# A change to a kernel

A Trainium2 kernel in raw Bass. Each change is traced through the code before it is run; then its result is given, and at the end why.

## The inputs

From the reference program:

~~~python
D_MODEL = 1024
BATCH = 1
SEQ = 512
DEPTH = 4
N_MIXERS = 4
EPS = 1e-6
CONV_WIDTH = 1024
CONV_K = 3
FOX_HEADS = 8
FOX_HEAD_DIM = 128
FOX_WIDTH = FOX_HEADS * FOX_HEAD_DIM
Q_BLOCK = 128
GDN_HEADS = 8
GDN_HEAD_DIM = 128
GDN_WIDTH = GDN_HEADS * GDN_HEAD_DIM
GDN_CONV_K = 4
GDN_CHUNK = 64
SWA_HEADS = 16
SWA_KV_HEADS = 4
SWA_GROUP = SWA_HEADS // SWA_KV_HEADS
SWA_HEAD_DIM = 64
SWA_WIDTH = SWA_HEADS * SWA_HEAD_DIM
SWA_KV_WIDTH = SWA_KV_HEADS * SWA_HEAD_DIM
WINDOW = 128
ROPE_THETA = 10000.0
N_CONV_LAYERS = (DEPTH + 3) // 4
N_FOX_LAYERS = (DEPTH + 2) // 4
N_GDN_LAYERS = (DEPTH + 1) // 4
N_SWA_LAYERS = DEPTH // 4
DEPTH_2 = 1
N_MEM = 256
SB_HEADS = 8
SB_HEAD_DIM = 64
SB_WIDTH = SB_HEADS * SB_HEAD_DIM
ML_HEADS = 4
ML_HEAD_DIM = 128
ML_WIDTH = ML_HEADS * ML_HEAD_DIM
ML_CONV = 4
ML_CHUNK = 128
XA_HEADS = 4
XA_HEAD_DIM = 128
XA_WIDTH = XA_HEADS * XA_HEAD_DIM
N_BRANCH = 3
D_FF = 2816
FF_CONV = 3
IN_TOTAL = sum(IN_SIZES)
_drawn_inputs = setup_inputs
def setup_inputs(seed=0):
    out = dict(first_inputs(seed))
    for name, value in second_inputs(seed + 1).items():
        if name != "x":
            out[name + "_2"] = value
    return out
def setup_inputs(seed=0):
    import zlib
    import numpy as np
    out = dict(_drawn_inputs(seed))
    spreads = {}
    factors = {'swa_sinks': 8.0,
     'g_mix_2': 4.313,
     'ml_conv_b_2': 64.0,
     'ml_b_i_2': 200.0,
     'ml_g_out_2': 34.358,
     'g_mem_2': 8.0,
     'xa_g_q_2': 8.0,
     'xa_g_k_2': 8.0,
     'g_ffn_2': 13.55,
     'ff_conv_b_2': 27.482}
    for name, (base, spread) in spreads.items():
        noise = np.random.default_rng([zlib.crc32(name.encode()), seed]).standard_normal(out[name].shape)
        drawn = base * np.exp(spread * noise) if base else spread * noise
        out[name] = __import__('jax').numpy.asarray(drawn.astype(out[name].dtype))
    for name, factor in factors.items():
        out[name] = (out[name] * factor).astype(out[name].dtype)
    return out
~~~

## The kernel

This version passes the check below. Parts that the changes do not touch are left out, as marked.

~~~python
from contextlib import ExitStack
import numpy as np
import concourse.bass as bass
from concourse import mybir
P = 128
T = 512
D = 1024
NT = T // P
ND = D // P
MEM = 256
FOX_H = GDN_H = 8
ML_H = XA_H = 4
# ... lines 13 to 21 left out
def stream():
# ... lines 23 to 40 left out
    tile("gdn_w_gates", 0, ND, 2 * GDN_H, "xw2")
    for h in range(GDN_H):
        for part in range(4):
            tile("gdn_w_in", part * GDN_H + h, ND, P, "xw2")
# ... lines 45 to 124 left out
def block_program(nc, a, out):
# ... lines 126 to 128 left out
    with ExitStack() as ctx:
# ... lines 130 to 132 left out
        def s(name):
            if name not in sems:
                sems[name] = ctx.enter_context(nc.semaphore(name))
            return sems[name]
# ... lines 137 to 154 left out
        ps_att = ctx.enter_context(nc.psum_tensor("ps_att", [P, 4, T], f32))
# ... lines 156 to 183 left out
        def blk(ap, i, n=1):
            return ap[:, i * P:(i + n) * P]
# ... lines 186 to 192 left out
        gdn_rows = nc.dram_tensor("gdn_rows", (GDN_H, T), f32, kind="Internal").ap()
        rstd_mem = sb("rstd_mem", [P, MEM])
        gate_w = sb("gate_w", [P, ND, 2 * GDN_H])
        OFF = [0, 512, 1024, 896]
        W4 = 1280
        A = carve()
        conv = dict(c=A(T), u=A(2 + T), t=A(T), b=A(T), z=A(T), s=A(T))
        angle = dict(pos=arena[:, 8 * T:9 * T], ang=arena[:, 9 * T:10 * T], kk=arena[:, 10 * T:11 * T])
        A = carve()
        fox = dict(q=A(2, T), k=A(2, T), v=A(2, T), z=A(2, T), L=A(NT, T), PT=A(NT, T), cb=A(T), vt=A(NT, P),
                   c=A(T), ab=A(T), r1=A(T), ones=A(T), st=A(3, NT))
        A = carve()
        gdn = dict(q=A(2, T), k=A(2, T), v=A(2, T), z=A(2, T), qd=A(2, T), DT=A(T), LT=A(T), Tm=A(T), U=A(T),
                   QK=A(T), eG=A(2, T), kd=A(T), beta=A(T), g=A(T), u=A(3 + T), t=A(T), n=A(T),
                   S=A(P), cols=A(4, NT, 8), ea=A(1), kss=A(NT), kr=A(NT), kroot=A(NT), kc=A(2, NT))
        gdn.update(el=gdn["qd"][:, 0, :], eg=gdn["qd"][:, 1, :], r1=gdn["DT"], r2=gdn["LT"], r3=gdn["kd"], ones=gdn["QK"],
                   nwT=gdn["LT"], vn=gdn["Tm"], X=[None] + [spare[:, i, :] for i in range(6)], Uc=spare[:, 0, NT * HD:], kbg=spare[:, 6, :], vb=spare[:, 7, :])
        mem_sq = arena[:, 14 * T:14 * T + ND * MEM]
        A = carve()
        swa = dict(k=A(4, T), v=A(2, T), q=A(T), qr=A(T), z=A(3, T), cos=arena[:, ARENA - T:ARENA], L=[A(NT, 2 * P) for _ in range(3)],
                   PT=A(2, 2 * NT - 1, P), st=A(8, NT))
        swa["L"].append(sq[:, 1:3, :].rearrange("p a (b c) -> p (a b) c", b=2))
        A = carve()
        mk = A(2 * ND, MEM)
# ... lines 217 to 219 left out
        A = carve()
        A(2 * XA_H * MEM)
        ml = dict(q=A(2, T), k=A(2, T), v=A(T), o=A(2, T), u=A(3 + T), t=A(T), m=A(T), nm=A(T), M=A(T), em=A(T),
                  rn=A(T), den=A(T), t2=A(T), ST=A(W4), vt=A(NT, P), gc=A(NT, 4), sums=A(T))
        ml.update(g=ml["t2"], ones=ml["rn"], r1=ml["den"])
        A = carve()
        A(2 * XA_H * MEM)
        sbk = dict(q=A(2, T), k=A(2, T), v=A(T), vt=A(NT, P), spare=A(T))
        sbk["vt"] = [sbk["vt"], sbk["spare"].rearrange("p (a b) -> p a b", a=NT)]
        Q_AT = {3: 0, 2: T, 0: T + 3 * P, 1: 2 * T}
        room = [A(W4) for _ in range(5)]
# ... lines 231 to 235 left out
        sbk["qk"] = [sbk["q"], sbk["k"]]
        A = carve()
        A(2 * XA_H * MEM)
        xa = dict(q=A(4, T), L=A(NT, MEM), PT=A(2, T), n=A(T), st=A(3, NT))
        xa["sq"] = [xa["PT"][:, 1, :], sq[:, 1, :], sq[:, 2, :], sq[:, 0, :]]
        mg = dict(m=A(ND, T), sg=A(2, T), t=A(T))
        A = carve()
        A(8 * T)
        ff = dict(v=A(2 + T), g=A(2 + T), tv=A(T), tg=A(2, T), s=A(2, T))
        A = carve()
        A(2 * XA_H * MEM)
        sq2 = A(3, T)
# ... lines 248 to 278 left out
        GDN_FILL = {"tok": 4, "squares": 4, "A": 0, "U0": 3}
        LEVEL_FILL = (0, 2, 2, 1, 1, 2, 1)
        LAST_FILL = sum(GDN_FILL.values())
# ... lines 282 to 316 left out
        def _(pool):
            pool.memset(v_tmp[:, 0:P], 1.0 / D).then_inc(s("mean_set"), 1)
            for n, (w, i, k0, kc, c, _, _, _, _, t) in enumerate(UNITS):
# ... lines 320 to 324 left out
                elif ASIDE.get(n) == "gdn_w_out":
                    pool.wait_ge(s("gdn_T"), 5 * (GDN_H - 2) + 4)
                elif ASIDE.get(n) == "swa_w_out":
                    pool.wait_ge(s("sm_scores"), SCORES["swa"] + 4 * (ND - 2))
                elif n >= SPLIT:
# ... lines 330 to 332 left out
        def _(dve):
# ... lines 334 to 347 left out
            def subtract(n):
# ... lines 349 to 358 left out
                elif ASIDE.get(n) == "swa_w_out":
# ... lines 360 to 406 left out
            def residual(tiles, norm, beside=None, together=0):
# ... lines 408 to 413 left out
                for m in range(ND):
                    if m >= together:
                        added(m)
                    elif m != 1:
# ... lines 418 to 502 left out
            for r in range(FOX_H + 1):
# ... lines 504 to 508 left out
                if h >= 0:
                    st = F["st"]
                    dve.wait_ge(s("fox_cb"), 16 * (h + 1))
                    for i in range(NT):
# ... lines 513 to 516 left out
                        step(tt(blk(F["L"][:, i, :], i), blk(F["L"][:, i, :], i), mat("causal_add"), add))
# ... lines 518 to 564 left out
            def gdn_tile(r, part):
# ... lines 566 to 577 left out
                if n and r == 0:
                    dve.wait_ge(s("gdn_silu"), n)
# ... lines 580 to 596 left out
            gate_rows(tile_of("gdn_w_gates", 0), "gdn_w_gates", F["r2"][R8, :], GDN_H, False)
# ... lines 598 to 608 left out
            for c in range(NT):
                dve.tensor_tensor_scan(blk(F["g"][R8, :], c), blk(F["ones"][R8, :], c), blk(F["r2"][R8, :], c), 0.0, mult, add).then_inc(s("gdn_cumsum"), 1)
# ... lines 611 to 633 left out
            def gdn_decay(h):
                if h == 0:
                    gdn_columns()
                dve.wait_ge(s("gdn_G"), 16 * (h + 1))
                for c in range(NT):
                    stt(blk(F["DT"], c), blk(F["eG"][:, h % 2, :], c), F["cols"][:, 3, c, h:h + 1], mat("before"), add, mn).then_inc(s("gdn_diff"), 1)
                dve.wait_ge(s("gdn_diff"), NT * (h + 1))
            def gdn_head(h, fill, more):
                q_ = F["q"][:, h % 2, :]
                if h:
                    gdn_out_squares(h - 1)
                gdn_decay(h)
                if h:
                    gdn_gate(h - 1)
                fill(GDN_FILL["tok"])
                dve.wait_ge(s("gdn_tok"), 2 * h + 1)
                dve.wait_ge(s("gdn_kss"), h + 1)
                step(tt(chunks(F["kbg"])[:, 1:, :], chunks(ps_att[:, 1, :])[:, 1:, :], wide(F["cols"][:, 1, 1:, h]), mult))
                dve.wait_ge(s("gdn_kroot"), h + 1)
                step(tt(F["kc"], F["cols"][:, 0:3:2, :, h], F["kr"].unsqueeze(1).to_broadcast([P, 2, NT]), mult))
                tt(chunks(F["kd"])[:, 0:NT - 1, :], chunks(ps_att[:, 1, :])[:, 0:NT - 1, :], wide(F["kc"][:, 1, 0:NT - 1]), mult).then_inc(s("gdn_kd"), 1)
                dve.wait_ge(s("gdn_tok"), 2 * h + 2)
                tt(chunks(F["vb"]), chunks(ps_att[:, 2, :]), wide(F["kroot"]), mult).then_inc(s("gdn_vb"), 1)
                dve.wait_ge(s("gdn_decay"), h + 1)
                step(tt(chunks(F["DT"]), chunks(F["DT"]), wide(F["kc"][:, 0, :]), mult))
                dve.wait_ge(s("gdn_vb"), h + 1)
                if h == GDN_H - 1:
                    weights(tile_of("gdn_w_out", 0))
                fill(GDN_FILL["squares"])
                fill(GDN_FILL["A"])
                dve.wait_ge(s("gdn_A"), 2 * h + 1)
                step(tt(F["LT"], ps_att[:, 0, :], F["DT"], mult))
                if h == 0:
                    step(dve.memset(chunks(F["U"])[HD:, :, 0:HD], 0.0))
                U0 = chunks(F["Uc"])
                for top in (0, HD):
                    step(tt(U0[top:top + HD], chunks(F["LT"])[top:top + HD, :, top:top + HD], over_chunks(mat("pairs0_ident")[top:top + HD, 0:HD], HD), mult))
                step(tt(U0, U0, over_chunks(mat("pairs0_ident")[:, HD:]), add))
                dve.transpose(F["Tm"][:, 0:NT * HD], F["Uc"]).then_inc(s("gdn_T0"), 1)
                dve.wait_ge(s("gdn_A"), 2 * h + 2)
                tt(F["QK"], ps_att[:, 1, :], F["DT"], mult).then_inc(s("gdn_QK"), 1)
                if h == GDN_H - 1:
                    weights(tile_of("gdn_w_out", 1))
                fill(2)
                fill(2, held=True)
                for l in range(1, 7):
                    d = 1 << l
                    part = lambda ap: ap[:, 0:NT * HD].rearrange("p (b two d) -> p b two d", two=2, d=d)[:, :, 0, :]
                    dve.wait_ge(s("gdn_XT"), 6 * h + l)
                    if l < 6:
                        sign = mat("pairs1234")[:, (l - 1) * HD // 2:l * HD // 2] if l < 5 else mat("pairs5")[:, 0:HD // 2]
                        tt(part(F["X"][l]).rearrange("p (c b) d -> p c b d", c=NT), ps_att[:, 2, 0:P].rearrange("p (c b d) -> p c b d", c=NT, d=d),
                           over_chunks(sign).rearrange("p c (b d) -> p c b d", d=d), mult).then_inc(s("gdn_X"), 1)
                    else:
                        ts(F["X"][l][HD:, 0:NT * HD], ps_att[HD:, 2, 0:NT * HD], -1.0, mult).then_inc(s("gdn_X"), 1)
                    dve.wait_ge(s("gdn_X"), 6 * h + l)
                    if l == 1:
                        more(1)
                    else:
                        fill(1)
                    if l < 6:
                        dve.wait_ge(s("gdn_TX"), 5 * h + l)
                        tt(part(F["Tm"]), part(F["Tm"]), ps_att[:, 1, 0:P].rearrange("p (b d) -> p b d", d=d), add).then_inc(s("gdn_T"), 1)
                        dve.wait_ge(s("gdn_T"), 5 * h + l)
                        if l == 3:
                            dve.wait_ge(s("gdn_eG"), h + 1)
                            dve.wait_ge(s("gdn_silu"), 3 * h + 1)
                            step(tt(F["qd"][:, h % 2, P:], q_[:, P:], F["eG"][:, h % 2, P:], mult))
                        if l == 4 and 0 < h < GDN_H - 1:
                            gdn_out_scale(h - 1)
                        if l == 1 and h == GDN_H - 1:
                            gdn_out_scale(h - 1)
                        if l == 2 and h == GDN_H - 1:
                            step(dve.tensor_copy(y_hi[:, h - 1, :], v_tmp[:]))
                        if l == 4 and h == GDN_H - 1:
                            tt(y_lo[:, h - 1, :], v_tmp[:], y_hi[:, h - 1, :].bitcast(f32), sub).then_inc(s("y_ready"), 1)
                            dve.wait_ge(s("y_ready"), made("y_ready"))
                    if l == 1:
                        more(1)
                        fill(1)
                    fill(LEVEL_FILL[l], held=l == 1)
# ... lines 715 to 721 stand in the diff
                    if c < NT - 1:
                        dve.wait_ge(s("gdn_S"), (NT - 1) * h + c + 1)
                        if c == 0:
                            dve.tensor_copy(F["S"], ps_aux[:, 0:P]).then_inc(s("gdn_state"), 1)
                        else:
                            stt(F["S"], F["S"], F["eG"][:, h % 2, (c + 1) * P - 1:(c + 1) * P], ps_aux[:, 0:P], mult, add).then_inc(s("gdn_state"), 1)
                        dve.wait_ge(s("gdn_state"), made("gdn_state"))
                    fill(1)
            def gdn_out_squares(h):
                dve.wait_ge(s("gdn_osq"), h + 1)
                tt(sq[:, 0, :], sq[:, 0, :], sq[:, 1, :], add).then_inc(s("gdn_osum"), 1)
            def gdn_gate(h):
                dve.wait_ge(s("z_silu"), h + 17)
                dve.wait_ge(s("gdn_osq"), h + 1)
                stt(v_tmp[:], ps_att[:, 0, :], col("gdn_norm_w"), F["z"][:, h % 2, :], mult, mult).then_inc(s("gdn_o"), 1)
                dve.wait_ge(s("gdn_o"), h + 1)
            def gdn_out_scale(h):
                dve.wait_ge(s("gdn_rno"), h + 1)
                tt(v_tmp[:], v_tmp[:], sq[:, 2, :], mult).then_inc(s("gdn_on"), 1)
                dve.wait_ge(s("gdn_on"), made("gdn_on"))
            pieces = iter(())
            for r in range(GDN_H + 1):
                done = 0 if r else 3 * ND
                def fill(n, held=False):
                    nonlocal done, pieces
                    for _ in range(n):
                        if r < GDN_H and done < 4 * ND:
                            if done % ND == ND - 1:
                                for _ in pieces:
                                    pass
                                pieces = gdn_tile(r, done // ND)
                        done += 1
                        if not held:
                            next(pieces, None)
                def more(n):
                    for _ in range(n):
                        next(pieces, None)
                if r:
                    gdn_head(r - 1, fill, more)
                while done < 4 * ND:
                    fill(1)
                for _ in pieces:
                    pass
            gdn_out_squares(GDN_H - 1)
            gdn_gate(GDN_H - 1)
            gdn_out_scale(GDN_H - 1)
            split(v_tmp[:], y_hi[:, GDN_H - 1, :], y_lo[:, GDN_H - 1, :], "y_ready")
            def mem_normed(m):
                dve.wait_ge(s("mem_hi"), m + 1)
                stt(memv[1][:, m, :], memx[:, m, :], col("g_mem_2", m), memv[0][:, m, :].bitcast(f32), mult, sub).then_inc(s("mem_ready"), 1)
            residual([tile_of("gdn_w_out", m) for m in range(ND)], 3, mem_normed, BANKS)
            F = swa
            for L in F["L"]:
                step(dve.memset(L[:, 0, 0:P], 0.0))
            dve.wait_ge(s("rstd_ready"), 4)
            dve.wait_ge(s("swa_sin"), 2)
            for kt in range(2):
                kx, half = F["z"][:, 1 + kt, :], HD // 2
                evac(tile_of("swa_w_in", 8 + kt), kx)
                for to in range(0, P, half):
                    src = slice(to ^ half, (to ^ half) + half)
                    last = stt(F["qr"][to:to + half, :], kx[src, :], 1.0 if to & half else -1.0, F["sin"][src, :], mult, mult)
                step(last)
                step(tt(kx, kx, F["cos"], mult))
                tt(kx, kx, F["qr"], add).then_inc(s("swa_k"), 1)
                dve.wait_ge(s("swa_k"), made("swa_k"))
            for vt in range(2):
                if vt:
                    dve.wait_ge(s("v_turned"), VT["swa"] + vt)
                evac(tile_of("swa_w_in", 10 + vt), F["q"])
            step(tt(F["cos"], F["cos"], rstd[:], mult))
            step(tt(F["sin"], F["sin"], rstd[:], mult))
            dve.wait_ge(s("v_turned"), VT["swa"] + 2)
            def swa_query(j):
                ps, freed = take(tile_of("swa_w_in", j))
                dve.wait_ge(s("swa_raw"), j + 1)
                tt(F["q"], ps, F["cos"], mult).then_inc(s(freed), 1)
                dve.wait_ge(s(freed), reads(tile_of("swa_w_in", j)))
            def swa_rope(j):
                step(tt(F["qr"], F["qr"], F["sin"], mult))
# ... lines 802 to 869 left out
            for m in range(ND):
                if m >= BANKS:
                    swa_added(m)
                elif m != 1:
# ... lines 874 to 941 left out
            def sb_tile(part, j, ahead=True):
                evac(tile_of("w_sb", part * 4 + j), sbk["v"] if part == 2 else sbk["qk"][part][:, j % 2, :], ahead=ahead)
# ... lines 944 to 950 left out
            for r in range(ML_H + 1):
                h = r - 1
                for part in range(4):
# ... lines 954 to 991 left out
                    if r < ML_H:
# ... lines 993 to 1003 left out
                        elif part == 2:
# ... lines 1005 to 1009 left out
                    elif part == 0:
# ... lines 1011 to 1116 left out
        def _(act):
# ... lines 1118 to 1140 left out
            def square(k, m):
# ... lines 1142 to 1145 left out
                elif m == ND - 1:
                    act.wait_ge(s("sq_joined"), 1)
                elif m > 2:
# ... lines 1149 to 1243 left out
            def gdn_tile(r, part):
# ... lines 1245 to 1247 left out
                def tap():
                    t, n, j = tile_of("gdn_w_in", part * 8 + r), 3 * r + part, part * 8 + r
                    act.wait_ge(bank_read(t), reads(t))
                    act.wait_ge(s("gdn_silu"), n)
# ... lines 1252 to 1261 left out
                activation(dst, F["t"], ACT.Silu).then_inc(s("gdn_silu"), 1)
# ... lines 1263 to 1273 left out
            for c in range(NT):
                activation(blk(F["el"][R8, :], c), blk(F["g"][R8, :], c), ACT.Exp, scale=-1.0, bias=F["g"][R8, (c + 1) * P - 1:(c + 1) * P]).then_inc(s("gdn_eg"), 1)
# ... lines 1276 to 1280 left out
            def gdn_decay(h):
# ... lines 1282 to 1285 left out
                if h < GDN_H - 1:
                    act.wait_ge(s("gdn_state"), (NT - 1) * h)
                    gdn_rows_G(h + 1)
            def gdn_key_norms(h):
                use(ACT.Exp)
                act.wait_ge(s("gdn_tok"), 2 * h + 1)
                for c in range(NT):
                    last = activation(blk(F["n"], c), blk(ps_att[:, 1, :], c), ACT.Square, accum_out=F["kss"][:, c:c + 1])
# ... lines 1294 to 1298 left out
            def gdn_head(h, fill):
                gdn_key_norms(h)
                gdn_decay(h)
                fill(GDN_FILL["tok"])
                if h:
                    gdn_rms(h - 1)
                act.wait_ge(s("gdn_silu"), 3 * h + 1)
                activation(sq[:, 1, :], F["q"][:, h % 2, :], ACT.Square, scale=EPS ** 0.5 * P)
                fill(GDN_FILL["squares"])
# ... lines 1308 to 1311 left out
                fill(GDN_FILL["A"])
                fill(GDN_FILL["U0"])
# ... lines 1314 to 1330 left out
                activation(F["nwT"][:, P:], ps_att[:, 2, P:], ACT.Copy, scale=-1.0).then_inc(s("gdn_nw"), 1)
# ... lines 1332 to 1334 left out
                if h < GDN_H - 1:
# ... lines 1336 to 1345 left out
            for r in range(GDN_H + 1):
                done = 0 if r else 3 * ND
                def fill(n):
                    nonlocal done, pieces
                    for _ in range(n):
                        if r < GDN_H and done < 4 * ND:
                            if done % ND == ND - 1:
                                for _ in pieces:
                                    pass
                                pieces = gdn_tile(r, done // ND)
                        done += 1
                        next(pieces, None)
# ... lines 1358 to 1365 left out
            gdn_rms(GDN_H - 1)
# ... lines 1367 to 1593 left out
        def _(pe):
# ... lines 1595 to 1601 left out
            def project(chunks):
                for _ in range(chunks):
# ... lines 1604 to 1622 left out
                    elif operand == "mem":
# ... lines 1624 to 1639 left out
            def three_one(k, j):
                n = at[0] + j
                weight, i, _, kc, c, operand, tokens, first, last, t = UNITS[n]
                if k == 0:
                    need("w_split", n + 1)
                    if t == FOURTH:
                        pe.wait_ge(s("gdn_U"), 7 * GDN_H)
# ... lines 1647 to 1677 left out
            def tr(o, i, n=P):
                return pe.transpose(o, i, mat("ident")[0:n, 0:n])
# ... lines 1680 to 1697 left out
                pe.matmul(ps_lin[:, t, :], wh, xw_lo[:, k, :], start=False, stop=False)
                last = pe.matmul(ps_lin[:, t, :], wl, xw_hi[:, k, :], start=False, stop=k == ND - 1)
                if k == ND - 1:
                    last.then_inc(s("unit_done"), 1)
            for k in range(ND + 4):
                for t in range(BANKS):
                    if 0 <= k - 2 * t < ND:
                        first_tile(t, k - 2 * t)
                if k < JOINED:
                    square_sum(k)
                if k == ND - 2:
                    joined_squares()
            at[:] = (BANKS, 0)
            tile(4 * ND - BANKS)
            tile(ND)
            pe.wait_ge(s("mats_in"), 16)
            tile()
            project(ND // 2)
            sum_squares(1)
            tile()
            F = fox
            for r in range(FOX_H + 1):
                h = r - 1
                b = h % 2
                if 0 < r < FOX_H:
                    tile()
                if h >= 0:
                    pe.wait_ge(bank_read(tile_of("fox_w_in", h)), reads(tile_of("fox_w_in", h)))
                    pe.wait_ge(bank_read(tile_of("fox_w_in", 8 + h)), reads(tile_of("fox_w_in", 8 + h)))
                    pe.wait_ge(s("fox_pt_dve"), 2 * h)
                    pe.wait_ge(s("fox_pt_act"), 2 * h)
                    for i in range(NT):
                        (mm_last if i == NT - 1 else mm)(ps_att[:, i, 0:(i + 1) * P], blk(F["q"][:, b, :], i), F["k"][:, b, 0:(i + 1) * P]).then_inc(s("sm_scores"), 1)
                if r < FOX_H:
                    tile()
                else:
                    three(0, 1)
                if h >= 0:
                    pe.wait_ge(bank_read(tile_of("fox_w_in", 16 + h)), reads(tile_of("fox_w_in", 16 + h)))
                    pe.wait_ge(*aux("v_out", h + 1))
                    for i in range(NT):
                        last = tr(blk(ps_aux, i), blk(F["v"][:, b, :], i))
                        if i == NT - 1:
                            last.then_inc(s("v_turned"), 1)
                if r < FOX_H:
                    tile()
                else:
                    three(1, 4)
                if h >= 0:
                    pe.wait_ge(s("fox_scored"), NT * (h + 1))
                    for j in range(NT):
                        for i in range(j, NT):
                            pe.wait_ge(s("sm_p"), NT * h + i + 1)
                            last = tr(blk(ps_att[:, j, :], i), blk(F["L"][:, i, :], j))
                            if i == NT - 1:
                                last.then_inc(s("sm_turned"), 1)
                if r < FOX_H:
                    tile()
                else:
                    three(4, 5)
                if h >= 0:
                    pe.wait_ge(*aux("head_out", h + 1))
                    for j in range(NT):
                        pe.wait_ge(s("fox_pt_act" if j % 2 else "fox_pt_dve"), 2 * h + j // 2 + 1)
                        last = mm(ps_aux[:, j * P:], F["vt"][:, j, :], F["PT"][:, j, j * P:], j == 0, j == NT - 1)
                        if j == NT - 1:
                            last.then_inc(s("sm_out"), 1)
            three(5, ND)
            tile(ND - BANKS)
            tile()
            F = gdn
            def gdn_columns():
                pe.wait_ge(s("rows_ready"), 2)
                pe.wait_ge(*aux("columns", 1))
                for i, name in enumerate(("beta", "eg", "el", "r2")):
                    for c in range(NT):
                        last = tr(ps_aux[:, (i * NT + c) * 8:(i * NT + c + 1) * 8], blk(F[name][0:8, :], c), n=8)
                        if i == 3 and c == NT - 1:
                            last.then_inc(s("rows_turned"), 1)
            def four(o, l, r, start=True, stop=True):
# ... lines 1778 to 1805 stand in the diff
                pe.wait_ge(s("gdn_kd"), h + 1)
                four(Y, lambda c: blk(k_, c), lambda c: blk(q_, c)).then_inc(s("gdn_A"), 1)
                fill(GDN_FILL["U0"])
                pe.wait_ge(s("gdn_vb"), h + 1)
                fill(1)
                for l in range(1, 7):
                    d = 1 << l
                    n = HD // 2 if l < 5 else HD
                    tiles = [(c, slice(b, b + n), b, b % HD) for c in range(NT) for b in range(0, P, n)]
                    half = lambda ap, at, i: ap[:, at:at + HD].rearrange("p (b two d) -> p b two d", two=2, d=d)[:, :, i, :]
                    to = lambda ap, c: ap[:, c * HD // 2:(c + 1) * HD // 2].rearrange("p (b d) -> p b d", d=d)
                    if l == 1:
                        pe.wait_ge(s("gdn_T0"), h + 1)
                    else:
                        pe.wait_ge(s("gdn_T"), 5 * h + l - 1)
                    if l < 6:
                        for c, rows, b, off in tiles:
                            last = mm(to(Z[rows], c), F["LT"][rows, c * P + b:c * P + b + n], half(F["Tm"][rows], c * HD, 0))
                    else:
                        for c in range(NT):
                            last = mm(Z[HD:, c * HD:(c + 1) * HD], F["LT"][0:HD, c * P + HD:(c + 1) * P], F["Tm"][0:HD, c * HD:(c + 1) * HD])
                    last.then_inc(s("gdn_XT"), 1)
                    fill(1)
                    if l == 1:
                        pe.wait_ge(s("gdn_QK"), h + 1)
                    else:
                        pe.wait_ge(s("gdn_U"), 7 * h + l - 1)
                    pe.wait_ge(s("gdn_X"), 6 * h + l)
                    if l < 6:
                        for c, rows, b, off in tiles:
                            last = mm(to(Y[rows], c), F["Uc"][rows, c * HD + off:c * HD + off + n], half(F["X"][l][rows], c * HD, 0))
                        last.then_inc(s("gdn_TX"), 1)
                        for c, rows, b, off in tiles:
                            last = mm(to(V[rows], c), F["X"][l][rows, c * HD + off:c * HD + off + n], half(F["Uc"][rows], c * HD, 1))
                    else:
                        for c in range(NT):
                            last = mm(V[0:HD, c * HD:(c + 1) * HD], F["X"][l][HD:, c * HD:(c + 1) * HD], F["Uc"][HD:, c * HD:(c + 1) * HD])
# ... lines 1843 to 1854 stand in the diff
                        pe.wait_ge(s("gdn_state"), (NT - 1) * h + c)
                        mm(blk(W[c], c), blk(F["nwT"], c), F["S"], False, True).then_inc(s("gdn_vn"), 1)
# ... lines 1857 to 1864 stand in the diff
                        mm(ps_aux[:, 0:P], blk(F["kd"], c), blk(F["vn"], c)).then_inc(s("gdn_S"), 1)
                    last = mm(blk(X, c), blk(F["vn"], c), blk(F["QK"], c), not c, True)
                    if c == NT - 1:
                        last.then_inc(s("gdn_out"), 1)
                    else:
                        if c == 0:
                            mm(blk(Y, 1), blk(F["U"], 1), blk(F["vb"], 1), True, False)
                        fill(1)
            def gdn_squares(h):
                pe.wait_ge(*aux("gdn_rno", h + 1))
                pe.wait_ge(s("gdn_osum"), h + 1)
                mm_last(ps_aux[:], mat("mean_h"), sq[:, 0, :]).then_inc(s("gdn_oss"), 1)
            for r in range(GDN_H + 1):
                done = [0]
                def fill(n, r=r, done=done):
                    for _ in range(n):
                        if r < GDN_H and done[0] < 4 * ND:
                            project(1)
                        if r == GDN_H and done[0] in LAST_PIECE:
                            three_one(*LAST_PIECE[done[0]])
                        done[0] += 1
                if r:
                    gdn_head(r - 1, fill)
                else:
                    fill(2)
                    sum_squares(2)
                    fill(4 * ND - 2)
                fill(max(0, 4 * ND - done[0]))
            three_one(1, BANKS)
            gdn_squares(GDN_H - 1)
            for j in range(BANKS):
                three_one(6, j)
            three_one(2, BANKS)
            for j in range(BANKS):
                three_one(7, j)
            for k in range(3, ND):
                three_one(k, BANKS)
            at[:] = (at[0] + BANKS + 1, 0)
            tile(ND - 3 - BANKS)
            pe.wait_ge(*aux("rstd_mem", 1))
            pe.wait_ge(s("mem_sq"), 4)
            for m in range(ND):
                last = mm(ps_aux[:, 0:MEM], mat("mean_d"), mem_sq[:, m * MEM:(m + 1) * MEM], m == 0, m == ND - 1)
            last.then_inc(s("mem_ss"), 1)
            tile(3)
            sum_squares(3)
            tile()
            F = swa
            tile(2)
            for vt in range(2):
                project(2 if vt == 0 else 3)
                pe.wait_ge(bank_read(tile_of("swa_w_in", 10 + vt)), reads(tile_of("swa_w_in", 10 + vt)))
                pe.wait_ge(*aux("swa_v", vt + 1))
                for i in range(NT):
                    last = tr(blk(ps_aux, i), blk(F["q"], i))
                    if i == NT - 1:
                        last.then_inc(s("v_turned"), 1)
            tile(2)
            def swa_scores(j):
                pe.wait_ge(s("swa_q"), j + 1)
                if j:
                    pe.wait_ge(s("swa_pt"), 4 * (j - 1))
                else:
                    pe.wait_ge(s("swa_kdup"), 2)
                    pe.wait_ge(s("gdn_o"), GDN_H)
                    pe.wait_ge(s("gdn_nw"), GDN_H)
                for i in range(NT):
                    lo = max(0, i - 1)
                    for half in range(2):
                        d = slice(half * HD, (half + 1) * HD)
                        last = mm(ps_att[:, 2 * half + i // 2, SWA_BASE[i]:SWA_BASE[i] + (i + 1 - lo) * P],
                                  blk(F["q"][d, :], i), F["k"][d, j // 2, lo * P:(i + 1) * P])
                        if i % 2:
                            last.then_inc(s("sm_scores"), 1)
            def swa_turn(j, more):
                pe.wait_ge(s("sm_max"), SM["swa"] + min(2 * j + 4, 2 * ND))
                for half in range(2):
                    if half:
                        pe.wait_ge(s("swa_p1"), j + 1)
                    else:
                        pe.wait_ge(s("sm_p"), SCALED["swa"] + j + 1)
                    for i in range(NT):
                        ps, base = ps_att[:, 2 * half + i // 2, :], SWA_BASE[i]
                        for part in range(0 if i else 1, 2):
                            last = tr(ps[:, base:base + P], F["L"][2 * half + j % 2][:, i, part * P:(part + 1) * P])
# ... lines 1950 to 1998 left out
            for i in range(2 * XA_H):
                last = tr(blk(ps_att[:, 2 + i // 4, :], i % 4), blk(mem_v[:, i // 2, :], i % 2))
# ... lines 2001 to 2005 left out
            for j in range(NT):
                last = tr(ps_aux[:, j * 4:(j + 1) * 4], blk(F["g"][0:4, :], j), n=4)
                if j == NT - 1:
                    last.then_inc(s("rows_turned"), 1)
            def sb_scores(j):
                pe.wait_ge(bank_read(tile_of("w_sb", j)), reads(tile_of("w_sb", j)))
                pe.wait_ge(bank_read(tile_of("w_sb", 4 + j)), reads(tile_of("w_sb", 4 + j)))
                for i in (3, 2, 0, 1):
                    for half in range(2):
# ... lines 2015 to 2022 left out
                        ins = mm(o, blk(sbk["q"][d, j % 2, :], i), sbk["k"][d, j % 2, 0:(i + 1) * P])
                        if i != 2:
                            ins.then_inc(s("sb_z"), 1)
            for r in range(ML_H + 1):
                h = r - 1
                b = h % 2
                for part in range(4):
                    if h >= 0:
                        if part == 0:
# ... lines 2032 to 2036 left out
                            for j in range(NT):
                                mm(ps_att[:, j, j * P:], blk(F["k"][:, b, :], j), F["q"][:, b, j * P:]).then_inc(s("ml_scores"), 1)
                        if part == 1:
                            pe.wait_ge(bank_read(tile_of("w_ml", 2 * ML_H + h)), reads(tile_of("w_ml", 2 * ML_H + h)))
                            pe.wait_ge(*aux("v_out", FOX_H + h + 1))
                            for j in range(NT):
                                last = tr(blk(ps_aux, j), blk(F["v"], j))
# ... lines 2044 to 2064 left out
            def sb_weights(n, scored):
# ... lines 2066 to 2068 left out
                for b in (2, 0, 3, 1):
                    for i in range(b, NT):
                        at = OFF[b] + (i - b) * P
                        last = tr(ps_att[:, at // T, at % T:at % T + P], blk(F["L"][n % 4][:, Q_AT[i]:], b))
# ... lines 2073 to 2081 left out
            def sb_turn(j):
                pe.wait_ge(bank_read(tile_of("w_sb", 8 + j)), reads(tile_of("w_sb", 8 + j)))
                pe.wait_ge(*aux("sb_v", j + 1))
                for i in range(NT):
                    last = tr(blk(ps_aux, i), blk(F["v"], i))
# ... lines 2087 to 2118 left out
            for h in range(XA_H):
                pe.wait_ge(s("xa_q"), h + 1)
                for i in range(NT):
                    last = mm(ps_att[:, i // 2, (i % 2) * MEM:(i % 2 + 1) * MEM], blk(F["q"][:, h, :], i), mem_k[:, h, :])
# ... lines 2123 to 2129 left out
                for b in range(2):
                    for i in range(NT):
                        last = tr(blk(ps_att[:, 2 + b, :], i), F["L"][:, i, b * P:(b + 1) * P])
# ... lines 2133 to 2136 left out
                for b in range(2):
                    last = (mm_last if b else mm)(ps_aux[:], blk(mem_v[:, h, :], b), F["PT"][:, b, :], not b, bool(b))
# ... lines 2139 to 2150 left out
def kernel(**inputs):
# ... lines 2152 to 2156 left out
    arrays = {
# ... lines 2158 to 2165 left out
        "gdn_w_gates": weight_tiles(gdn[:, 4096:], 2 * GDN_H),
# ... lines 2167 to 2180 left out
~~~

## The check

Each version is built for the chip and then run in the instruction-level simulator with its race detector on. The run must end, and the outputs must be finite and agree with the reference within bounds. A version can fail by a data race, a semaphore race, a deadlock, NaN or inf, wrong values, a read of memory that it has not written, or a refusal by the build. The simulator fills memory that was never written with NaN and refuses most reads of bytes that still belong to an earlier tile. The race detector takes semaphore waits and drains, with what follows from them, as order. Queue order serves between TensorE's matmuls and transposes, except in the row-tile case below; on another engine it does not order a compute instruction's write after an earlier compute instruction's read, whatever the distance. It also counts as data races, when nothing orders them, two engines on one PSUM bank and 32-partition quadrant, reads included; two matmuls from different row tiles of one tiling mode into one bank and quadrant; and two Pool instructions in which different Q7 cores both read or both write the same 16 partitions, the cores being counted from each operand's start partition. A wait on an engine's compute instruction covers its earlier compute instructions. Most reads of SBUF or PSUM bytes last written under another tensor's name are refused, padding included.

## Change 1, to the kernel above

~~~diff
--- before.py
+++ after.py
@@ -715,7 +715,7 @@
                 fill(1)
                 for c in range(NT):
                     dve.wait_ge(s("gdn_vn"), NT * h + c + 1)
-                    dve.tensor_copy(blk(F["vn"], c), blk(ps_att[:, 2 if c == 2 else 1, :], c)).then_inc(s("gdn_vn_out"), 1)
+                    dve.tensor_copy(blk(F["vn"], c), blk(ps_att[:, (1, 1, 2, 3)[c], :], c)).then_inc(s("gdn_vn_out"), 1)
                     dve.wait_ge(s("gdn_vn_out"), made("gdn_vn_out"))
                     if c == 0 and 0 < h < GDN_H - 1:
                         split(v_tmp[:], y_hi[:, h - 1, :], y_lo[:, h - 1, :], "y_ready")
@@ -1778,28 +1778,31 @@
                 for c in range(NT):
                     last = mm(blk(o, c), l(c), r(c), start, stop)
                 return last
+            def gdn_keys(h):
+                pe.wait_ge(s("gdn_silu"), 3 * h + 2)
+                for c in range(NT):
+                    last = tr(blk(ps_att[:, 1, :], c), blk(F["k"][:, h % 2, :], c))
+                last.then_inc(s("gdn_tok"), 1)
+            def gdn_values(h):
+                pe.wait_ge(s("gdn_silu"), 3 * h + 3)
+                for c in range(NT):
+                    last = tr(blk(ps_att[:, 2, :], c), blk(F["v"][:, h % 2, :], c))
+                last.then_inc(s("gdn_tok"), 1)
             def gdn_head(h, fill):
-                q_, k_, v_ = (F[n][:, h % 2, :] for n in "qkv")
+                q_, k_ = (F[n][:, h % 2, :] for n in "qk")
                 X, Y, Z, V = (ps_att[:, i, :] for i in range(4))
                 B = lambda name: (lambda c: blk(F[name], c))
                 fill(1)
-                pe.wait_ge(s("gdn_vn_out"), NT * h)
-                pe.wait_ge(s("gdn_silu"), 3 * h + 2)
-                for c in range(NT):
-                    last = tr(blk(Y, c), blk(k_, c))
-                last.then_inc(s("gdn_tok"), 1)
+                if h == 0:
+                    gdn_keys(0)
                 fill(GDN_FILL["tok"] - 1)
                 if h == 0:
                     gdn_columns()
-                pe.wait_ge(s("gdn_nw"), h)
-                pe.wait_ge(s("gdn_silu"), 3 * h + 3)
-                for c in range(NT):
-                    last = tr(blk(Z, c), blk(v_, c))
-                last.then_inc(s("gdn_tok"), 1)
+                    gdn_values(0)
+                fill(GDN_FILL["squares"])
+                fill(GDN_FILL["A"])
                 if h:
                     gdn_squares(h - 1)
-                fill(GDN_FILL["squares"])
-                fill(GDN_FILL["A"])
                 pe.wait_ge(s("gdn_osq"), h)
                 pe.wait_ge(s("gdn_o"), h)
                 four(X, lambda c: blk(k_, c), lambda c: blk(k_, c)).then_inc(s("gdn_A"), 1)
@@ -1843,12 +1846,13 @@
                     last.then_inc(s("gdn_XU"), 1)
                     fill(LEVEL_FILL[l])
                 pe.wait_ge(s("gdn_U"), 7 * h + 7)
-                W = (Y, Y, Z, Y)
+                W = (Y, Y, Z, V)
                 mm(blk(Y, 0), blk(F["U"], 0), blk(F["vb"], 0)).then_inc(s("gdn_vn"), 1)
                 for c in range(1, NT):
                     last = mm(blk(Z, c), blk(F["kbg"], c), blk(F["U"], c))
                 last.then_inc(s("gdn_w"), 1)
-                fill(1)
+                if h == GDN_H - 1:
+                    fill(1)
                 for c in range(NT):
                     if c:
                         pe.wait_ge(s("gdn_nw"), h + 1)
@@ -1857,8 +1861,11 @@
                         mm(blk(X, c), F["S"], blk(F["qd"][:, h % 2, :], c), True, False)
                     if 0 < c < NT - 1:
                         mm(blk(W[c + 1], c + 1), blk(F["U"], c + 1), blk(F["vb"], c + 1), True, False)
-                    if c == NT - 1:
+                    if c == NT - 1 and h == GDN_H - 1:
                         fill(1)
+                    elif c == NT - 1:
+                        gdn_keys(h + 1)
+                        gdn_values(h + 1)
                     pe.wait_ge(s("gdn_vn_out"), NT * h + c + 1)
                     if c < NT - 1:
                         pe.wait_ge(*aux("gdn_state", (NT - 1) * h + c + 1))
~~~

### Trace

1. Hunks, in order.
 - DVE vn copy: the bank for c = 0..3 goes from (1,1,2,1) to (1,1,2,3).
 - PE: `gdn_keys` (bank 1) and `gdn_values` (bank 2) are split out. Only h == 0 calls them at the head's start. Waits `gdn_vn_out` NT*h and `gdn_nw` h are removed. `gdn_squares(h - 1)` moves behind the 4 "squares" fills.
 - W becomes (Y, Y, Z, V), so c = 3 uses ps_att bank 3. One fill is kept only for the last head.
 - At c = 3, earlier heads run keys/values of h + 1, and the last head still runs `fill(1)`.

2. Do writer and reader agree on the bank? PE writes `W[c]` in banks 1,1,2,3 and DVE reads `(1, 1, 2, 3)[c]`. They agree on all four trips. The 4-byte PSUM read is legal for VectorE.

3. Is bank 1 free when `gdn_keys(h + 1)` writes it? Its readers in head h are the kbg and kd products and ACT's key norm squares, all behind PE's `gdn_kd` wait, the QK product, covered by `gdn_QK`, the Tm additions, covered by the `gdn_T` wait at l = 6, and the vn copies c = 0 and 1. Trip c = 2 waits for `gdn_vn_out` 4h+3 before trip 3 starts. That closes it without the removed 4h+4 wait, since copy 3 no longer reads bank 1.

4. Is bank 2 free for `gdn_values(h + 1)`? ACT's nwT read is covered by `pe.wait_ge(s("gdn_nw"), h + 1)` at c >= 1. DVE's copy 2 is covered by 4h+3. Both are satisfied before c = 3 writes.

5. Can the earlier `gdn_tok` let DVE overwrite something PE still reads? kbg (spare 6) was read by the w matmuls, kd by the S matmul of c = 2 at the latest, and vb by the c + 1 = 3 matmul of trip 2. All are PE instructions before the transposes, and the wait on the transpose covers them. QK, Tm/vn and LT/nwT are rewritten only after a `gdn_A` wait, which PE issues after the c = 3 matmuls. ACT's kss rewrite follows `gdn_tok`, which follows DVE's copy 2. These close.

6. Can the silu waits deadlock? PE fills in head h: 1+3+4+0+3+1 = 12, levels 6+9 = 15, total 27, then c = 0,1,2 make 30. The q, k and v units need 24 chunks, so `gdn_silu` 3(h+1)+3 has its projections. DVE has made 31 fills before copy 3. The v pieces begin at the 24th, and the z pieces are made only at the 32nd, after copy 3 and after v is drained. The z chunks 31 and 32 follow on PE through `fill(max(0, 4 * ND - done[0]))`. ACT's end of head (lines 1336 to 1345) is left out. Whether v's silu precedes a wait on `gdn_out` there cannot be seen; the printed lines give no cycle.

7. Does moving `gdn_squares` block anyone? ACT waits in `gdn_rms(h - 1)` before its own fills 5 to 8. In heads 1 to 6 PE's fills 1 to 8 are one unit, and the previous round's pieces were drained. ps_aux use keeps its order: squares, then S. DVE needs nothing from squares before `gdn_A`. No cycle appears.

8. First head: with h = 0 the dropped waits had value 0. Keys come after `fill(1)`, and values after `gdn_columns`, as before. Last head, h = 7: no keys or values for head 8. Its fills are 27, 28, then four, making 32.

9. Who else uses bank 3 around the chain? Within a head, V is read by ACT for U. `pe.wait_ge(s("gdn_U"), 7 * h + 7)` closes that. At c = 2, `mm(blk(W[c + 1], c + 1), ..., True, False)` starts a group in bank 3, block 3. At c = 3 the nwT matmul with start False adds to it. In heads 0 to 6 PE meanwhile writes only ps_lin, ps_aux, X, and banks 1 and 2. That holds.

10. In head 7 the fills are `three_one(*LAST_PIECE[done[0]])`. `three_one` has `if t == FOURTH: pe.wait_ge(s("gdn_U"), 7 * GDN_H)`. Which memory is FOURTH? Its definition is left out. PSUM has 8 banks; ps_att holds 4 and ps_aux one [P, T] fp32 bank, leaving three for ps_lin. The only condition on FOURTH is that head 7's U reads are over, and those are the reads of V. Banks 0, 1 and 2 are all used by the chain after gdn_U 56. FOURTH is therefore taken to be ps_att bank 3.

11. When is its first piece issued? After the head come `three_one(1, BANKS)`, later `(2, BANKS)` and `(3.., BANKS)`. No printed call makes (0, BANKS), so it is in LAST_PIECE. With its gdn_U 56 wait it belongs at a fill index from 26 to 31; the exact index is left out.

12. Take index 31, the fill at c = 3. PE issues the nwT matmul into bank 3 with `.then_inc(s("gdn_vn"), 1)`, the X matmul, then `fill(1)`, and only then waits for `gdn_vn_out` 32. The piece writes all of bank 3 while DVE's copy 3, released by gdn_vn 32, reads bank 3 block 3. Nothing orders the two. The PSUM page says engines on one bank and quadrant must be kept apart. Before the change copy 3 read bank 1, and this was harmless.

13. Take an index from 26 to 29. The piece writes its k = 0 partial sum, then trip 2's start matmul clears the bank's has_written bits and overwrites block 3. `three_one(1, BANKS)` then overwrites instead of adding, giving wrong values on a chip. At index 30 the piece overwrites block 3 between U·vb and the nwT addition, so on a chip vn is wrong. No index in this range is clean.

14. Which is likelier? There are 18 pieces for k = 0..5 and j = 0..2, plus (0, BANKS), which makes 19 for head 7's 32 fills. The latency-bound c = 3 fill was kept deliberately for head 7, and the fourth bank frees last, with (1, BANKS) following directly after the head. Index 31 is the natural place, and it gives the race.

15. Weighing: the heads before the last stand as printed. The fault is the last head's vn in bank 3, which the output projection's fourth accumulator already occupies. The forecast is a data race between the `three_one` matmul and the DVE copy for c = 3. A fault in bank 3's accumulation comes second, if the piece sits earlier.

Verdict before the run: it fails with a data race (chance of passing: 12 in 100).

### Result

The version failed with a data race.

~~~text
PsumBankConflict: PSUM bank conflict (core 0): DVE READ(ps_att) and the earlier PE WRITE(ps_att) both use PSUM bank 6, partitions 0-31, and nothing orders them: the earlier instruction is PE instruction #5138 and engine DVE is only synchronized with PE instructions through #5134.
Prior Instruction I-14687 :  PE Matmult out=[dt.float32@ps_att_set+1536:[[2048, 128], [1, 512]]] in=[dt.float32r@y_hi_set:[[4096, 128], [1, 512]], dt.float32r@aside_set+2048:[[4096, 128], [1, 128]]] start_tensor_calc=False stop_tensor_calc=False tile_size=(128, 128) tile_position=(0, 0) 
Current Instruction I-4161 : DVE TensorCopy wait:S[gdn_vn]>=32 out=[dt.float32@arena_set+6528:[[13072, 128], [1, 128]]] in=[dt.float32@ps_att_set+1920:[[2048, 128], [1, 128]]]  update:S[gdn_vn_out]++1
~~~

## Trying a fix

Step 12 names it: `gdn_vn` >= 32 is head 7, c = 3. DVE reads ps_att+1920, block 3 of bank 3; PE #5138, a `three_one` matmul, writes that bank from +1536, beyond #5134. Head 7 must keep its last block in bank 1.

~~~diff
--- before.py
+++ after.py
@@ -716,5 +716,5 @@
                 for c in range(NT):
                     dve.wait_ge(s("gdn_vn"), NT * h + c + 1)
-                    dve.tensor_copy(blk(F["vn"], c), blk(ps_att[:, (1, 1, 2, 3)[c], :], c)).then_inc(s("gdn_vn_out"), 1)
+                    dve.tensor_copy(blk(F["vn"], c), blk(ps_att[:, (1, 1, 2, 3 if h < GDN_H - 1 else 1)[c], :], c)).then_inc(s("gdn_vn_out"), 1)
                     dve.wait_ge(s("gdn_vn_out"), made("gdn_vn_out"))
                     if c == 0 and 0 < h < GDN_H - 1:
@@ -1847,5 +1847,5 @@
                     fill(LEVEL_FILL[l])
                 pe.wait_ge(s("gdn_U"), 7 * h + 7)
-                W = (Y, Y, Z, V)
+                W = (Y, Y, Z, V if h < GDN_H - 1 else Y)
                 mm(blk(Y, 0), blk(F["U"], 0), blk(F["vb"], 0)).then_inc(s("gdn_vn"), 1)
                 for c in range(1, NT):
~~~

Head 7 has no keys to transpose into bank 1, so its c = 3 block can stay there as before the change. Trip 1 waits for `gdn_vn_out` 30 before trip 2 starts that block, so copy 1 is over; no count moves. Writer and reader take the same bank in every head. Heads 0 to 6 keep bank 3 and the early transposes. A later fault from the moved `gdn_squares` is the remaining risk, and a small one. Chance of passing: 90 in 100.

The patched version passed the check.

The pass confirms that head 7's c = 3 block is safe in bank 1 and that the moved `gdn_squares` hides no second fault; it was not run on a chip. The two hunks, tested only together, cure the fault and add no wait. Given up is bank 3 for head 7. The try's "must keep its last block in bank 1" is too strong: head 7's `fill(1)` at c = 3, placed behind `pe.wait_ge(s("gdn_vn_out"), NT * h + c + 1)`, would order the pair too.

## Why change 1 failed

The deciding rule, in the message and the Trainium skill's PSUM page, is that two engines on one bank and 32-partition quadrant need an order. Before change 1 copy 3 read bank 1, which the filler does not write.

A chip could be harmed: for accesses that overlap in time that page reports a collision error and wrong read data, and the piece also overwrites block 3, which the copy may still have to read.

The trace in hindsight. Step 12 decided it. Steps 10, 11 and 14 rested on left-out lines: bank 3 for `FOURTH` and fill index 31 for its first piece were inferred. The message confirms the bank, and its gap from #5134 to #5138 fits index 31. Step 13's wrong values at indices 26 to 30 were a branch for another placement, which the message does not show. One detail of it is false for block 3: trip 2's start matmul sets that block's has_written bits again, so `three_one(1, BANKS)` would add there, onto the vn data, and would overwrite only in the other blocks. On a chip the values would be wrong either way. The patched version's pass also settles, in the simulator, step 6's doubt about a cycle through the unseen ACT lines and the early key and value transposes.

To carry over. When a loop's result is moved to another PSUM bank, list what else uses that bank on each trip, the last one and filler work included, and check that something orders each such access with the read, such as a wait on the reader's completion before a later write.
